# A change to a kernel

A Trainium2 kernel in raw Bass. Each change is traced through the code before it is run; then its result is given, and at the end why.

## The inputs

From the reference program:

~~~python
D_MODEL = 1024
BATCH = 1
SEQ = 256
DEPTH = 1
NORM_EPS = 1e-5
GLA_HEADS = 4
GLA_DK = 128
GLA_DV = 256
GLA_GATE_RANK = 16
GLA_TAU = 16.0
GLA_CHUNK = 64
SWA_Q_HEADS = 16
SWA_KV_HEADS = 2
SWA_GROUP = SWA_Q_HEADS // SWA_KV_HEADS
SWA_HEAD_DIM = 64
SWA_WINDOW = 128
ROPE_THETA = 10000.0
N_EXPERTS = 32
TOP_K = 4
D_FF = D_MODEL
SWIGLU_LIMIT = 7.0
SWIGLU_ALPHA = 1.702
MOE_BLOCK = 256
SPLIT_SIZES = (
    GLA_HEADS * GLA_DK,
    GLA_HEADS * GLA_DK,
    GLA_HEADS * GLA_DV,
    GLA_HEADS * GLA_DV,
    GLA_GATE_RANK,
    SWA_Q_HEADS * SWA_HEAD_DIM,
    SWA_KV_HEADS * SWA_HEAD_DIM,
    SWA_KV_HEADS * SWA_HEAD_DIM,
    D_MODEL,
    D_MODEL,
)
D_IN = sum(SPLIT_SIZES)
kernel_name = "hybrid_gla_swa_sink_moe"
_drawn_inputs = setup_inputs
def setup_inputs(seed: int = 0) -> dict:
    key = jax.random.key(seed)
    ks = jax.random.split(key, 20)
    f32 = jnp.float32
    L = DEPTH
    def nrm(k, shape, scale):
        return jax.random.normal(k, shape, f32) * scale
    return {
        "x": nrm(ks[0], (BATCH, SEQ, D_MODEL), 1.0),
        "g_mix": 1.0 + nrm(ks[1], (L, D_MODEL), 0.02),
        "w_in": nrm(ks[2], (L, D_MODEL, D_IN), D_MODEL ** -0.5),
        "b_in": nrm(ks[3], (L, D_IN), 0.02),
        "w_gla_gate": nrm(ks[4], (L, GLA_GATE_RANK, GLA_HEADS * GLA_DK), GLA_GATE_RANK ** -0.5),
        "b_gla_gate": nrm(ks[5], (L, GLA_HEADS * GLA_DK), 0.5),
        "g_gla_head": 1.0 + nrm(ks[6], (L, GLA_DV), 0.02),
        "w_gla_out": nrm(ks[7], (L, GLA_HEADS * GLA_DV, D_MODEL), (GLA_HEADS * GLA_DV) ** -0.5),
        "sinks": nrm(ks[8], (L, SWA_Q_HEADS), 1.0),
        "w_swa_out": nrm(ks[9], (L, SWA_Q_HEADS * SWA_HEAD_DIM, D_MODEL), (SWA_Q_HEADS * SWA_HEAD_DIM) ** -0.5),
        "w_out": nrm(ks[10], (L, D_MODEL, D_MODEL), D_MODEL ** -0.5),
        "g_ffn": 1.0 + nrm(ks[11], (L, D_MODEL), 0.02),
        "w_router": nrm(ks[12], (L, D_MODEL, N_EXPERTS), D_MODEL ** -0.5),
        "b_router": nrm(ks[13], (L, N_EXPERTS), 0.01),
        "w_e1": nrm(ks[14], (L, N_EXPERTS, D_MODEL, 2 * D_FF), D_MODEL ** -0.5),
        "b_e1": nrm(ks[15], (L, N_EXPERTS, 2 * D_FF), 0.01),
        "w_e2": nrm(ks[16], (L, N_EXPERTS, D_FF, D_MODEL), D_FF ** -0.5),
        "b_e2": nrm(ks[17], (L, N_EXPERTS, D_MODEL), 0.01),
        "g_final": 1.0 + nrm(ks[18], (D_MODEL,), 0.02),
    }
def setup_inputs(seed=0):
    import zlib
    import numpy as np
    out = dict(_drawn_inputs(seed))
    spreads = {}
    factors = {'g_gla_head': 3.36, 'sinks': 3.502, 'b_e1': 8.0, 'b_e2': 8.0, 'g_final': 2.907}
    for name, (base, spread) in spreads.items():
        noise = np.random.default_rng([zlib.crc32(name.encode()), seed]).standard_normal(out[name].shape)
        drawn = base * np.exp(spread * noise) if base else spread * noise
        out[name] = __import__('jax').numpy.asarray(drawn.astype(out[name].dtype))
    for name, factor in factors.items():
        out[name] = (out[name] * factor).astype(out[name].dtype)
    return out
~~~

## The kernel

This version passes the check below. Parts that the changes do not touch are left out, as marked.

~~~python
from contextlib import ExitStack
import numpy as np
import concourse.bass as bass
from concourse import mybir
ALU = mybir.AluOpType
ACT = mybir.ActivationFunctionType
F32 = mybir.dt.float32
F32R = mybir.dt.float32r
BF16 = mybir.dt.bfloat16
U32 = mybir.dt.uint32
I32 = mybir.dt.int32
AX_X = mybir.AxisListType.X
P = 128
D = 1024
SEQ = 256
TT = SEQ // P
KT = D // P
# ... lines 18 to 23 left out
QH, HD = 16, 64
KVW = 256
HALF = HD // 2
QSCALE = HD ** -0.5
# ... lines 28 to 30 left out
NE = 32
TOPK = 4
SLOTS = 64
PASSES = SEQ // SLOTS
LIMIT = 7.0
ALPHA = 1.702
FT = D // P
BW = 512
NSLOT = 16
SLOTW = 2048
RING0 = 10
W_SLOTS = [1, 2, 4, 6, 8]
H_SLOTS = [3, 5, 7, 9]
HTL_SLOT = 0
CHW = 2 * SLOTW
NCHUNK = NSLOT // 2
CH1, CH2 = 4, 2
# ... lines 48 to 53 stand in the diff
NU = 2 * NB
KH = KT // 2
GATES_DONE = 2 * (BLOCKS.index("gb1") + 1)
SKVW = 384
TOKEN_MAJOR = {"sq0", "sq1", "skv", "gv0", "gv1", "gr0", "gr1", "wo0", "wo1"}
BIAS_ROWS = ["sq0", "sq1", "skv", "gv0", "gv1", "gr0", "gr1"]
NPJ = 3
# ... lines 61 to 64 left out
T_ID = 0
# ... lines 66 to 72 left out
T_THR = T_IOTA + SLOTS
T_HOT = T_THR + PASSES
NTAB = T_HOT + NE
def tables():
# ... lines 77 to 89 left out
    t[:, T_IOTA:T_IOTA + SLOTS] = np.arange(SLOTS)[None, :]
    t[:, T_THR:T_THR + PASSES] = np.arange(PASSES)[None, :] * SLOTS
# ... lines 92 to 94 left out
def program(nc, x, wblk, wskv, wgate, cv, rows, brow, tab, wrout, be1, be2, gfin, wexp, out):
    with ExitStack() as ctx:
        def sb(name, shape, dt=F32):
            return ctx.enter_context(nc.sbuf_tensor(name, shape, dt))
        def sem(name):
            return ctx.enter_context(nc.semaphore(name))
        shapes = {"HT": [P, KT, SEQ], "GV": [P, TT, D], "GR": [P, TT, D], "SQ": [P, TT, D], "SQR": [P, TT, D]}
        with ExitStack() as rounded:
            slots_R = [rounded.enter_context(nc.sbuf_tensor(f"slot{n}_R", [P, SLOTW], F32R)) for n in range(NSLOT)]
# ... lines 104 to 118 stand in the diff
        CV = sb("CV", [P, NCV])
        ROW = sb("ROW", [P, NROW])
        TAB = sb("TAB", [P, NTAB])
        WR = sb("WR", [P, KT, NE])
        BE1 = sb("BE1", [3 * NE, 2 * D], BF16)
        SM = sb("SM", [P, 168])
        NBI = sb("NBI", [P, 1], I32)
        tail = [RING0 * SLOTW]
        def in_tail(n):
            tail[0] += n
            assert tail[0] <= NSLOT * SLOTW
# ... lines 130 to 135 left out
        ident = TAB[:, T_ID:T_ID + P]
# ... lines 137 to 158 left out
        S_CNT, S_CMP, S_NP = small(152, 1), small(153, PASSES), small(157, 1)
        IDX = [sb(f"IDX{i}", [P, 8], U32) for i in range(TT)]
        RSR, DIAG = SIG[:, 0:SEQ], SIG[:, BW:BW + SEQ]
        def feature(t):
            return t[:].rearrange("p i d -> p (i d)").rearrange("p (k t) -> p k t", k=KT)
        def slot(s, rounded=False):
            return slots_R[s][:] if rounded else ring[:, s * SLOTW:(s + 1) * SLOTW]
        HTL, HTL_R = (slot(HTL_SLOT, r).rearrange("p (k t) -> p k t", k=KT) for r in (False, True))
# ... lines 167 to 171 left out
        HTf = HT[:].rearrange("p k t -> p (k t)")
        xn = GV
        xnT = HT
        GRf = GR[:].rearrange("p i d -> p (i d)")
        RK = GRf[:, 0:TT * 129].rearrange("p (i e) -> p i e", i=TT)
        GT_ = GRf[:, 264:264 + TT * NE].rearrange("p (i e) -> p i e", i=TT)
        LG = GRf[:, 328:328 + TT * NE].rearrange("p (i e) -> p i e", i=TT)
        MK = GRf[:, 392:392 + TT * NE].rearrange("p (i e) -> p i e", i=TT)
# ... lines 180 to 186 stand in the diff
        SQRf = SQR[:].rearrange("p i d -> p (i d)")
        SQf = SQ[:].rearrange("p i d -> p (i d)")
        XP = [a.bitcast(BF16).rearrange("p (i d) -> p i d", i=TT)
              for a in (SQRf[:, 0:D], SQRf[:, D:2 * D], GRf[:, D:2 * D])]
        REST = SQf.rearrange("p (i d) -> p i d", i=TT)
        XT = SQf[:, 0:512].rearrange("p (k c) -> p k c", k=KT)
        GLU, LIN, SGM = SQf[:, 512:1024], SQf[:, 1024:1536], SQf[:, 1536:2048]
        PTf = PTG[:].rearrange("p h b t -> p (h b t)")
        AT = PTf[:, 0:512]
        Y = PTf[:, 512:1024]
        SELG = PTf[:, 1024:1280].rearrange("p (i r c) -> p i r c", i=TT, r=2)
        SEL = PTf[:, 1280:1344].bitcast(BF16).rearrange("p (i c) -> p i c", i=TT)
        SELE = PTf[0:3 * NE, 1344:1376].bitcast(BF16)
        KDf = KD[:].rearrange("p i d -> p (i d)")
        KTf = KTT[:].rearrange("p g t -> p (g t)")
        MIX = [SIG[:, 0:BW], SIG[:, BW:D], KVf, KDf]
        GB = [PTf[:, 0:BW], PTf[:, BW:D], PTf[:, D:D + BW], KTf]
        SELT = BRW[:, 0, 0:SEQ]
        OUTB = GV
        PS = ctx.enter_context(nc.psum_tensor("PS", [P, 8, 512], F32))
        def bk(b, w=512, p=P):
            return PS[0:p, b, 0:w]
        x_in, ident_in, tab_in, cv_in, row_in = sem("x_in"), sem("ident_in"), sem("tab_in"), sem("cv_in"), sem("row_in")
        wg_in, wr_in, be1_in, be2_in, gfin_in = sem("wg_in"), sem("wr_in"), sem("be1_in"), sem("be2_in"), sem("gfin_in")
        unit_in = [sem(f"unit_in{q}") for q in range(len(W_SLOTS))]
        hi_ready = sem("hi_ready")
        lo_v, lo_p = sem("lo_v"), sem("lo_p")
        first_used = sem("first_used")
        bias_in = [sem(f"bias_in{q}") for q in range(2)]
        pj_full = [sem(f"pj_full{b}") for b in range(NPJ)]
        pj_free = [sem(f"pj_free{b}") for b in range(NPJ)]
        ssq0, var0, sd0 = sem("ssq0"), sem("var0"), sem("sd0")
        diag_ready, rsr_full, xt_full, ht_raw, ht_hi, ht_ready = (
            sem("diag_ready"), sem("rsr_full"), sem("xt_full"), sem("ht_raw"), sem("ht_hi"), sem("ht_ready"))
        lr_full, lr_ready, z_full, z_ready = sem("lr_full"), sem("lr_ready"), sem("z_full"), sem("z_ready")
        qrot_ready, qt_full, qt_ready = sem("qrot_ready"), sem("qt_full"), sem("qt_ready")
        krot_ready, kt_full, kt_ready = sem("krot_ready"), sem("kt_full"), sem("kt_ready")
        gate_neg, gate_sp, decay_in, decay_out = sem("gate_neg"), sem("gate_sp"), sem("decay_in"), sem("decay_out")
        gla_ops, gla_sc, gla_pt, gla_o, gla_sq, gla_var, gla_sd, gla_oa = (
            sem("gla_ops"), sem("gla_sc"), sem("gla_pt"), sem("gla_o"), sem("gla_sq"), sem("gla_var"), sem("gla_sd"), sem("gla_oa"))
        gla_zero = sem("gla_zero")
        gr_sig, gr_ready = sem("gr_sig"), sem("gr_ready")
        oat_full, oat_hi, oat_lo = sem("oat_full"), sem("oat_hi"), sem("oat_lo")
        obt_full, obt_hi, obt_lo = sem("obt_full"), sem("obt_hi"), sem("obt_lo")
        sw_s, sw_masked, sw_max, sw_exp = sem("sw_s"), sem("sw_masked"), sem("sw_max"), sem("sw_exp")
        sw_t, sw_ptA, sw_ptV, sw_o, sw_out = sem("sw_t"), sem("sw_ptA"), sem("sw_ptV"), sem("sw_o"), sem("sw_out")
        x_in1, lg_read = sem("x_in1"), sem("lg_read")
        rsf, xg_ready, out_a = sem("rsf"), sem("xg_ready"), sem("out_a")
        ht_lo_p, gr_half, be2_ready, ssqh, rp1, rp2 = (
            sem("ht_lo_p"), sem("gr_half"), sem("be2_ready"), sem("ssqh"), sem("rp1"), sem("rp2"))
        mix_ready, mix_hi, mix_lo = sem("mix_ready"), sem("mix_hi"), sem("mix_lo")
        ssq1, var1, sd1, xn_ready, xnT_full, xnT_ready, lg_full = (
            sem("ssq1"), sem("var1"), sem("sd1"), sem("xn_ready"), sem("xnT_full"), sem("xnT_ready"), sem("lg_full"))
# ... lines 240 to 245 stand in the diff
        y_ready, at_full, at_ready = sem("y_ready"), sem("at_full"), sem("at_ready")
        selg_ready, selT_full, selT_a, selT_b = sem("selg_ready"), sem("selT_full"), sem("selT_a"), sem("selT_b")
        sele_ready, xp1, rest1, xp2, xp3, be1_ready = (
            sem("sele_ready"), sem("xp1"), sem("rest1"), sem("xp2"), sem("xp3"), sem("be1_ready"))
        moe_done, xf_ready, ssqf, varf, sdf, out_ready, out_done = (
            sem("moe_done"), sem("xf_ready"), sem("ssqf"), sem("varf"), sem("sdf"), sem("out_ready"), sem("out_done"))
        scattered = sem("scattered")
        qt_cp, selg_raw, lin_ready = sem("qt_cp"), sem("selg_raw"), sem("lin_ready")
        dve_step, act_step = sem("dve_step"), sem("act_step")
# ... lines 255 to 261 left out
        def unit_width(u):
            return KH * (SKVW if BLOCKS[u // 2] == "skv" else BW)
# ... lines 264 to 266 left out
            n = sum(by_pool(m) == by_pool(u) for m in range(u + 1))
            eng.wait_ge(lo_p if by_pool(u) else lo_v, n + by_pool(u))
            if u == 0:
                eng.wait_ge(lo_p, 1)
        def landed(eng, u):
            fills = sum(w_slot(n) == w_slot(u) for n in range(u + 1))
            eng.wait_ge(unit_in[w_slot(u)], 16 * fills)
# ... lines 274 to 279 stand in the diff
            elif BLOCKS[u // 2] == "skv":
                eng.wait_ge(lr_full, 1)
            else:
                eng.wait_ge(pj_full[u % NPJ], u // NPJ + 1)
        def evacuated(eng, u):
            eng.wait_ge(pj_free[u % NPJ], u // NPJ + 1)
        @block.sync
        def _(sp):
            for i in range(TT):
                sp.dma_start(X[:, i, :], x[i * P:(i + 1) * P, :]).then_inc((x_in, x_in1)[i], 16)
            def bias(n):
                sp.dma_start(BRW[:, n % 2, :], brow[n:n + 1, :].partition_broadcast(P)).then_inc(bias_in[n % 2], 16)
            def first_chunk(c):
                s, dst = slot_of(c)
                if c == 0:
                    sp.wait_ge(gla_o, GH)
                    sp.wait_ge(sw_out, NGRP)
                if EARLY <= c < NCHUNK:
                    for n in (2 * s, 2 * s + 1):
                        if n in W_SLOTS:
# ... lines 300 to 307 stand in the diff
                if u >= len(W_SLOTS):
                    multiplied(sp, u - len(W_SLOTS))
                if BLOCKS[u // 2] == "skv":
                    sp.dma_start(w_unit(u), wskv[u % 2]).then_inc(unit_in[w_slot(u)], 16)
                else:
                    sp.dma_start(w_unit(u), wblk[u - 2 * (u >= 6)]).then_inc(unit_in[w_slot(u)], 16)
                if u == 0:
                    sp.dma_start(TAB[:, T_SWA:NTAB], tab[:, T_SWA:NTAB]).then_inc(tab_in, 16)
                if u in (1, 2):
                    bias(u - 1)
                for n in range(2, len(BIAS_ROWS)):
                    last = BLOCKS.index(BIAS_ROWS[n - 2])
                    if u == 2 * last + 7:
                        evacuated(sp, 2 * last)
                        evacuated(sp, 2 * last + 1)
                        bias(n)
                if u >= GATES_DONE + 2 and (u - GATES_DONE) % 2 == 0 and early < EARLY:
                    first_chunk(early)
                    early += 1
# ... lines 327 to 337 stand in the diff
            passes = sp.value_load(NBI[0:1, 0:1], min_val=1, max_val=PASSES)
            with sp.If(passes > 1):
                with sp.Fori(1, passes) as b:
                    with sp.Fori(0, NE // UNROLL) as i:
                        load_body(b * (NE // UNROLL) + i, i * UNROLL)
            for i in range(TT):
                sp.wait_ge(out_ready, i + 1)
                sp.dma_start(out[i * P:(i + 1) * P, BW:D], OUTB[:, i, BW:D]).then_inc(out_done, 16)
                if i == 0:
                    sp.wait_ge(out_a, 1)
                    sp.dma_start(out[0:P, 0:BW], OUTB[:, 0, 0:BW]).then_inc(out_done, 16)
            sp.wait_ge(out_done, 2 * 16 * TT)
        @block.gpsimd
        def _(pool):
# ... lines 352 to 356 left out
            pool.dma_start(ROW[:], rows.partition_broadcast(P)).then_inc(row_in, 16)
            pool.dma_start(WG[0:RANK, :], wgate).then_inc(wg_in, 16)
            pool.dma_start(WR[:], wrout).then_inc(wr_in, 16)
            def gr_finish(u):
                n, m = (u - 14) // 2, u % 2
                part = GR[:, m, n * BW:(n + 1) * BW]
                pool.wait_ge(gr_sig, u - 13)
                nc.gpsimd.tensor_tensor(part, part, SIG[:, m * BW:(m + 1) * BW], ALU.mult).then_inc(gr_half, 1)
# ... lines 365 to 368 left out
            for u in range(NU):
# ... lines 370 to 374 left out
                    pool.wait_ge(row_in, 16)
                if u in (19, 20):
                    gr_finish(u - 5)
                if u == 21:
                    gr_finish(16)
                    gr_finish(17)
                if u == 27:
# ... lines 382 to 393 stand in the diff
            pe.wait_ge(ident_in, 16)
            pe.wait_ge(x_in, 16)
            pe.wait_ge(x_in1, 16)
            for a in range(4):
                for q in range(4):
                    k, i = 2 * a + q // 2, q % 2
                    last = nc.tensor.transpose(PS[:, 4 + a, q * P:(q + 1) * P], X[:, i, k * P:(k + 1) * P], ident)
                last.then_inc(xt_full, 1)
                if a == 1:
                    pe.wait_ge(diag_ready, TT)
                    for i in range(TT):
                        last = mm(PS[:, 3, i * P:(i + 1) * P], TAB[:, T_ONE:T_ONE + P], DIAG[:, i * P:(i + 1) * P],
# ... lines 406 to 414 left out
            def dense(i, hooks={}):
# ... lines 416 to 418 left out
                w = KVW if name == "skv" else BW
                width = SKVW if name == "skv" else BW
                banks = []
                for kh in range(2):
# ... lines 423 to 425 left out
                    if name[:2] == "wo":
                        pe.wait_ge(mix_lo, 2 * (kh + 1))
                    def chain(dst, left, right):
                        for k in range(KH):
                            for a, b in ((0, 0), (1, 0), (0, 1)):
                                last = mm(dst, left(k, a), right(k, b), start=(kh == 0 and k == 0 and a + b == 0 and first),
                                          stop=(kh == 1 and k == KH - 1 and b == 1), skip_group_check=True)
                        return last
                    for half in range(2):
# ... lines 435 to 437 left out
                        first = True
                        if token:
                            last = chain(bk(b, w), lambda k, p: src[p][:, KH * kh + k, half * P:(half + 1) * P],
                                         lambda k, p: ws[p][:, k * width:k * width + w])
                        else:
                            for f in range(2):
                                first = f == 0
# ... lines 445 to 449 left out
                        elif half == 1 and name != "skv":
                            last.then_inc(first_used, 1)
                        if half == 1 and name == "skv":
                            first = True
                            last = chain(PS[:, 3, 0:SEQ], lambda k, p: ws[p][:, k * width + KVW:(k + 1) * width],
# ... lines 455 to 458 left out
            def transpose16(get_src, full):
                for a in range(4):
                    for q in range(4):
                        k, i = 2 * a + q // 2, q % 2
                        last = nc.tensor.transpose(PS[:, 4 + a, q * P:(q + 1) * P], get_src(i, k), ident)
                    last.then_inc(full, 1)
            def first_block():
                banks = [pj_bank(), pj_bank()]
                for u in range(2):
                    for a, b in ((0, 0), (1, 0), (0, 1)):
# ... lines 469 to 471 left out
                        elif a:
# ... lines 473 to 531 left out
            def values(n):
# ... lines 533 to 538 left out
                for hh in range(HG):
                    for st in range(i + 1):
                        last = mm(PS[:, 3, hh * HD:(hh + 1) * HD], PTS[:, n % 2, hh, st * P:(st + 1) * P],
                                  KVRAW[:, st, P + kv * HD:P + (kv + 1) * HD], start=(st == 0), stop=(st == i))
# ... lines 543 to 560 left out
            def gla_scores():
# ... lines 562 to 564 left out
                for h in range(GH):
                    w0, w1, w2 = (w[:, h * SEQ:(h + 1) * SEQ] for w in (W0, W1, W2))
                    gq, gk = GQT[:, h * SEQ:(h + 1) * SEQ], GKT[:, h * SEQ:(h + 1) * SEQ]
                    mm(PS[:, 4 + h, 0:P], w0[:, 0:P], w0[:, P:SEQ], start=True, stop=True)
                    for i in range(TT):
                        c = P + i * P
                        t0 = i * P
                        mm(PS[0:64, 4 + h, c:c + 64], w1[:, t0:t0 + 64], w1[:, t0 + 64:t0 + 128], start=True, stop=True)
                        for q in range(2):
                            s0 = t0 + 64 * q
                            mm(PS[64 * q:64 * q + 32, 4 + h, c + 64:c + 96], w2[:, s0:s0 + 32], w2[:, s0 + 32:s0 + 64],
                               start=True, stop=True)
                        for q in range(4):
                            s0 = t0 + 32 * q
                            last = mm(PS[32 * q:32 * q + 32, 4 + h, c + 96:c + 128], gk[:, s0:s0 + 32], gq[:, s0:s0 + 32],
                                      start=True, stop=True)
                last.then_inc(gla_sc, 1)
            def gla_output():
# ... lines 583 to 585 left out
                for h in range(GH):
                    v = slice(h * GDV, (h + 1) * GDV)
                    mm(PS[:, 4 + h, 0:GDV], PTG[:, h, 1, :], GV[:, 0, v], start=True, stop=True)
                    mm(PS[:, 4 + h, GDV:2 * GDV], PTG[:, h, 0, :], GV[:, 0, v], start=True, stop=False)
                    last = mm(PS[:, 4 + h, GDV:2 * GDV], PTG[:, h, 2, :], GV[:, 1, v], start=False, stop=True)
# ... lines 591 to 602 left out
            def new_x_t(n):
                for i in range(TT):
                    evacuated(pe, 2 * (NB - 2 + n) + i)
                    for k in range(KH * n, KH * (n + 1)):
                        q = 2 * (k % 2) + i
                        last = nc.tensor.transpose(PS[:, 4 + k // 2, q * P:(q + 1) * P], X[:, i, k * P:(k + 1) * P], ident)
                        if i == TT - 1 and k % 2 == 1:
                            last.then_inc(xnT_full, 1)
            def logits(n):
                if n == 0:
                    pe.wait_ge(xnT_ready, 2)
                for k in range(KH * n, KH * (n + 1)):
                    if k % 2 == 0:
                        pe.wait_ge(xnT_ready, k // 2 + 1)
                    for i in range(TT):
                        last = mm(PS[:, 4 + i, 0:NE], xnT[:, k, i * P:(i + 1) * P], WR[:, k, :],
                                  start=(k == 0), stop=(k == KT - 1))
                return last
# ... lines 621 to 627 stand in the diff
            residual(1, 0)
            tri, ones = TAB[:, T_TRI:T_TRI + P], TAB[:, T_ONE:T_ONE + P]
            pe.wait_ge(mask_ready, 1)
            mm(PS[:, 4, 0:NE], tri, MK[:, 0, :], start=True, stop=True)
            mm(PS[:, 4, NE:2 * NE], tri, MK[:, 1, :], start=True, stop=False)
            mm(PS[:, 4, NE:2 * NE], ones, MK[:, 0, :], start=False, stop=True)
# ... lines 634 to 640 stand in the diff
                        last = mm(PS[:, 7, k * SLOTS:(k + 1) * SLOTS], XP[n // TT][:, n % TT, k * P:(k + 1) * P],
                                  SEL[:, n % TT, :], start=(n == 0), stop=(n == 3 * TT - 1))
                last.then_inc(xg_full, 1)
            def scatter(i):
                for n in range(2):
                    rows = slice(n * SLOTS, (n + 1) * SLOTS)
                    last = mm(bk(2 * i + n), SELT[rows, i * P:(i + 1) * P], Y[rows, :],
                              start=False, stop=True, skip_group_check=True)
                return last
            def both_halves(b, lhsT, rhs, start, stop):
                for g in range(2):
                    last = mm(PS[g * SLOTS:(g + 1) * SLOTS, b, :], lhsT, rhs[:, g * 512:(g + 1) * 512],
                              start=start, stop=stop)
                return last
            pe.wait_ge(xp3, 1)
            pe.wait_ge(rp2, 1)
            pe.wait_ge(sel_ready, 1)
# ... lines 658 to 714 stand in the diff
            pe.wait_ge(selT_b, total + 1)
            for i in range(TT):
                scatter(i).then_inc(moe_done, 1)
        @block.scalar
        def _(act):
            fn = nc.scalar.activation
            steps = [0]
            def link(ins):
                steps[0] += 1
                ins.then_inc(act_step, 1)
                act.wait_ge(act_step, steps[0])
# ... lines 726 to 738 left out
            for i in range(TT):
                act.wait_ge((x_in, x_in1)[i], 16)
                fn(SQ[:, i, :], X[:, i, :], ACT.Square, accum_out=S_SS[:, i:i + 1]).then_inc(ssq0, 1)
# ... lines 742 to 754 left out
            def feature_major(i, dst, c, func):
                for half in range(2):
                    u = 2 * i + half
                    act.wait_ge(pj_full[u % NPJ], u // NPJ + 1)
                    for f in range(2):
                        n = 2 * half + f
                        last = fn(dst[half][:, f * SEQ:(f + 1) * SEQ], PS[:, u % NPJ, f * SEQ:(f + 1) * SEQ], func,
# ... lines 762 to 769 left out
            link(fn(W1, W0, ACT.Exp))
            fn(W1, W1, ACT.Ln, bias=1.0).then_inc(gate_sp, 1)
            feature_major(3, [GQT[:, c * BW:(c + 1) * BW] for c in range(2)], C_BQ, ACT.Identity)
            split(11)
            split(12)
            feature_major(4, [GKT[:, c * BW:(c + 1) * BW] for c in range(2)], C_BK, ACT.Identity)
# ... lines 776 to 792 left out
            def gr_sigmoid(u):
# ... lines 794 to 797 left out
                fn(SIG[:, m * BW:(m + 1) * BW], GR[:, m, n * BW:(n + 1) * BW], ACT.Sigmoid).then_inc(gr_sig, 1)
# ... lines 799 to 822 left out
            def high_t(dst, full, done):
                for a in range(4):
                    act.wait_ge(full, a + 1)
                    fn(dst[:, 2 * a:2 * a + 2, :], PS[:, 4 + a, :].rearrange("p (k t) -> p k t", k=2), ACT.Copy).then_inc(done, 1)
# ... lines 827 to 859 left out
            for u in range(2 * NB - 4, 2 * NB):
                n, i = (u - 2 * NB + 4) // 2, u % 2
                evacuated(act, u)
                fn(SQ[:, i, n * BW:(n + 1) * BW], X[:, i, n * BW:(n + 1) * BW], ACT.Square,
                   accum_out=S_SQ[:, 2 * i + n:2 * i + n + 1]).then_inc(ssq1, 1)
            act.wait_ge(var1, 1)
            fn(S_SD, S_VAR, ACT.Sqrt).then_inc(sd1, 1)
            for n, i in enumerate((1, 0)):
                act.wait_ge(xn_ready, n + 1)
                fn(XP[0][:, i, :], xn[:, i, :], ACT.Copy).then_inc(xp1, 1)
            act.wait_ge(rp1, 1)
            fn(XP[1][:, 1, :], REST[:, 1, :], ACT.Copy).then_inc(xp2, 1)
            act.wait_ge(rest1, 1)
            fn(XP[1][:, 0, :], REST[:, 0, :], ACT.Copy).then_inc(xp2, 1)
            for i in range(TT):
                act.wait_ge(top_ready, i + 1)
                fn(S_EG[i], S_V8[i][:, 0:TOPK], ACT.Exp, bias=S_NV[i], accum_out=S_ES4[i]).then_inc(eg_ready, 1)
            act.wait_ge(np_ready, 1)
            passes = act.value_load(NBI[0:1, 0:1], min_val=1, max_val=PASSES)
            with act.Fori(0, passes) as b:
                with act.Fori(0, NE) as e:
# ... lines 881 to 883 left out
                    act.wait_ge(at_full, done + 1)
                    fn(AT, bk(4), ACT.Copy).then_inc(at_ready, 1)
                    act.wait_ge(selT_full, done + 1)
                    act.wait_ge(scattered, done + 1)
                    fn(SELT[0:SLOTS, :], PS[0:SLOTS, 5, 0:SEQ], ACT.Copy).then_inc(selT_a, 1)
                    act.wait_ge(chunk_used, done * CH + CH)
                    fn(Y, bk(6), ACT.Copy).then_inc(y_ready, 1)
# ... lines 891 to 899 left out
            def first_half(i):
                act.wait_ge(rsf, i + 1)
                act.wait_ge(xg_ready, 2 * i + 1)
                fn(OUTB[:, i, 0:BW], X[:, i, 0:BW], ACT.Copy, scale=S_RS[:, i:i + 1]).then_inc(out_a, 1)
# ... lines 904 to 910 left out
            act.dma_start(out[P:2 * P, 0:BW], OUTB[:, 1, 0:BW]).then_inc(out_done, 16)
        @block.vector
        def _(dve):
            v = nc.vector
            steps = [0]
            def link(ins):
                steps[0] += 1
                ins.then_inc(dve_step, 1)
                dve.wait_ge(dve_step, steps[0])
# ... lines 920 to 929 left out
            for i in range(TT):
                v.tensor_scalar(DIAG[:, i * P:(i + 1) * P], ident, S_RS[:, i:i + 1], None, ALU.mult).then_inc(diag_ready, 1)
# ... lines 932 to 964 left out
            def token_major(u, dst, w, done=None):
# ... lines 966 to 969 left out
                v.tensor_tensor(dst, bk(u % NPJ, w), BRW[:, n % 2, 0:w], ALU.add).then_inc(pj_free[u % NPJ], 1)
# ... lines 971 to 1057 left out
            v.tensor_copy(KTT[:].rearrange("p g t -> p (g t)"), bk(3)).then_inc(kt_ready, 1)
# ... lines 1059 to 1098 left out
            for n in range(NGRP + 2):
                u = 10 + n
                evac = u % 2 == 1 and u < 18
                if evac:
                    dst, c = (GV, (u - 10) // 2 * BW) if u < 14 else (GR, (u - 14) // 2 * BW)
# ... lines 1104 to 1156 left out
            for i in (13, 14):
                for half in range(2):
# ... lines 1159 to 1161 left out
                    v.tensor_tensor(MIX[c], bk(u % NPJ), MIX[c], ALU.mult).then_inc(pj_free[u % NPJ], 1)
                biases(i - 13)
                rest(2 * i + 6)
            def mix_rest(c):
                dve.wait_ge(mix_hi, c + 1)
                v.tensor_tensor(MIX2[1][:, 2 * c:2 * c + 2, :].rearrange("p k t -> p (k t)"), MIX[c],
                                MIX2[0][:, 2 * c:2 * c + 2, :].bitcast(F32).rearrange("p k t -> p (k t)"),
                                ALU.subtract).then_inc(mix_lo, 1)
            for i in (15, 16):
                for half in range(2):
# ... lines 1172 to 1174 left out
                    v.tensor_tensor(GB[c], bk(u % NPJ), GB[c], ALU.mult).then_inc(pj_free[u % NPJ], 1)
# ... lines 1176 to 1179 left out
                if i == 15:
                    biases(2)
                    v.memset(Y, 0.0).then_inc(y_ready, 1)
                    rest(36)
            v.memset(SELT[0:SLOTS, :], 0.0).then_inc(selT_a, 1)
            v.memset(SELT[SLOTS:P, :], 0.0).then_inc(selT_b, 1)
            gffn = col(C_GFFN, KT)
            for i in (17, 18):
                for m in range(TT):
                    u = 2 * i + m
                    xs = X[:, m, (i - 17) * BW:(i - 16) * BW]
                    dve.wait_ge(pj_full[u % NPJ], u // NPJ + 1)
                    v.tensor_tensor(xs, bk(u % NPJ), xs, ALU.add).then_inc(pj_free[u % NPJ], 1)
                if i == 18:
                    dve.wait_ge(ssq1, 2 * TT)
                    link(v.tensor_reduce(S_SS, S_SQ.rearrange("p (i n) -> p i n", i=TT), AX_X, ALU.add))
                    v.tensor_scalar(S_VAR, S_SS, 1.0 / D, EPS, ALU.mult, ALU.add).then_inc(var1, 1)
# ... lines 1197 to 1201 left out
            link(v.reciprocal(S_RS, S_SD))
            def norm(i):
                v.tensor_scalar(xn[:, i, :], X[:, i, :], S_RS[:, i:i + 1], None, ALU.mult).then_inc(xn_ready, 1)
            norm(1)
            dve.wait_ge(lg_full, 1)
# ... lines 1207 to 1214 left out
            link(last)
# ... lines 1216 to 1218 left out
            link(last)
            for i in range(TT):
                last = v.tensor_copy(S_IF[i], IDX[i][:])
            link(last)
            top = [P, TT, TOPK, NE]
            experts = TAB[:, T_IOTA:T_IOTA + NE].unsqueeze(1).unsqueeze(1).broadcast_to(top)
            indices = SM[:, 114:114 + 8 * TT].rearrange("p (i k) -> p i k", i=TT)[:, :, 0:TOPK]
            link(v.tensor_tensor(OH, experts, indices.unsqueeze(3).broadcast_to(top), ALU.is_equal))
            v.tensor_reduce(MK, OH.rearrange("p i k e -> p i e k"), AX_X, ALU.add).then_inc(mask_ready, 1)
            dve.wait_ge(xp1, 2)
            v.tensor_tensor(REST[:, 0, :], xn[:, 0, :], XP[0][:, 0, :], ALU.subtract).then_inc(rest1, 1)
            dve.wait_ge(mask_ready, 1)
            link(v.tensor_scalar(BIG, MK, -1e6, 1e6, ALU.mult, ALU.add))
            dve.wait_ge(rank_full, 1)
            link(v.tensor_tensor(RK[:, :, 0:NE], BIG, PS[:, 4, 0:TT * NE].rearrange("p (i e) -> p i e", i=TT), ALU.add))
            iota = TAB[:, T_IOTA:T_IOTA + SLOTS].unsqueeze(1).broadcast_to([P, TT, SLOTS])
            iota2 = TAB[:, T_IOTA:T_IOTA + SLOTS].unsqueeze(1).unsqueeze(1).broadcast_to([P, TT, 2, SLOTS])
            def spread(a):
                return a.broadcast_to([P, a.shape[1], SLOTS])
            def spread2(a):
                return a.unsqueeze(3).broadcast_to([P, TT, 2, SLOTS])
            def hot(a):
                return TAB[0:3 * NE, a].broadcast_to([3 * NE, SLOTS])
            v.tensor_tensor(SEL, iota, spread(RK[:, :, 0:1]), ALU.is_equal).then_inc(sel_ready, 1)
            v.tensor_copy(SELE, hot(slice(T_HOT, T_HOT + 1))).then_inc(sele_ready, 1)
            dve.wait_ge(xp2, 2)
            v.tensor_tensor(XP[2][:, 0, :], REST[:, 0, :], XP[1][:, 0, :], ALU.subtract).then_inc(xp3, 1)
            v.memset(RK[:, :, PASSES * NE:PASSES * NE + 1], 1e6)
            for b in range(1, PASSES):
                last = v.tensor_scalar(RK[:, :, b * NE:(b + 1) * NE], RK[:, :, 0:NE], float(-b * SLOTS), None, ALU.add)
            link(last)
            link(v.tensor_reduce(S_CNT, PS[:, 4, 2 * NE:3 * NE], AX_X, ALU.max))
            link(v.tensor_scalar(S_CMP, TAB[:, T_THR:T_THR + PASSES], S_CNT, None, ALU.is_lt))
            link(v.tensor_reduce(S_NP, S_CMP, AX_X, ALU.add))
            v.tensor_copy(NBI[:], S_NP).then_inc(np_ready, 1)
            x_bank = PS[:, 7, :].rearrange("p (k c) -> p k c", k=KT)
            dve.wait_ge(xg_full, 1)
            v.tensor_tensor(XT, x_bank, spread(gffn.unsqueeze(2)), ALU.mult).then_inc(xt_ready, 1)
            dve.wait_ge(eg_ready, TT)
            for i in range(TT):
                last = v.reciprocal(S_RG[i], S_ES4[i])
            link(last)
            for i in range(TT):
                last = v.tensor_scalar(S_GT[i], S_EG[i], S_RG[i], None, ALU.mult)
            link(last)
            gates = SM[:, 144:144 + 4 * TT].rearrange("p (i k) -> p i k", i=TT)
            link(v.tensor_tensor(OG, OH, gates.unsqueeze(3).broadcast_to(top), ALU.mult))
            link(v.tensor_reduce(GT_, OG.rearrange("p i k e -> p i e k"), AX_X, ALU.add))
            dve.wait_ge(xp3, 1)
            dve.wait_ge(rp2, 1)
            v.memset(LIN, 0.0).then_inc(act_ready, 1)
            dve.wait_ge(np_ready, 1)
            passes = dve.value_load(NBI[0:1, 0:1], min_val=1, max_val=PASSES)
            with dve.Fori(0, passes) as b:
                with dve.Fori(0, NE) as e:
                    done = b * NE + e
                    dve.wait_ge(chunk_used, done * CH + 1)
                    v.tensor_tensor(SEL, iota, spread(RK[:, :, bass.ds(done + 1, 1)]), ALU.is_equal).then_inc(sel_ready, 1)
                    v.tensor_tensor(SELG, iota2, spread2(RK[:, :, bass.ds(done, 1)]), ALU.is_equal).then_inc(selg_raw, 1)
                    v.tensor_copy(SELE, hot(bass.ds(T_HOT + (e + 1) % NE, 1))).then_inc(sele_ready, 1)
                    dve.wait_ge(selg_raw, done + 1)
                    v.tensor_tensor(SELG, SELG, spread2(GT_[:, :, bass.ds(e, 1)]), ALU.mult).then_inc(selg_ready, 1)
                    dve.wait_ge(chunk_used, done * CH + CH1)
                    dve.wait_ge(act_ready, done + 1)
                    v.tensor_scalar(GLU, bk(4), LIMIT, None, ALU.min).then_inc(glu_ready, 1)
                    v.tensor_scalar(LIN, bk(5), -LIMIT, LIMIT, ALU.max, ALU.min).then_inc(u_read, 1)
                    dve.wait_ge(glu_ready, done + 1)
                    dve.wait_ge(u_read, done + 1)
                    v.scalar_tensor_tensor(LIN, LIN, 1.0, GLU, ALU.add, ALU.mult).then_inc(lin_ready, 1)
                    dve.wait_ge(lin_ready, done + 1)
                    dve.wait_ge(sgm_ready, done + 1)
                    v.tensor_tensor(LIN, LIN, SGM, ALU.mult).then_inc(act_ready, 1)
                    dve.wait_ge(xg_full, done + 2)
                    v.tensor_tensor(XT, x_bank, spread(gffn.unsqueeze(2)), ALU.mult).then_inc(xt_ready, 1)
                    dve.wait_ge(selT_full, done + 1)
                    dve.wait_ge(scattered, done + 1)
                    v.tensor_copy(SELT[SLOTS:P, :], PS[SLOTS:P, 5, 0:SEQ]).then_inc(selT_b, 1)
            dve.wait_ge(gfin_in, 16)
            for i in range(TT):
                dve.wait_ge(moe_done, i + 1)
                for n in range(2):
                    dve.wait_ge(ssqf, 2 * i + max(n, i) + 1)
                    if n == 1 - i:
                        link(v.tensor_tensor(S_SS[:, i:i + 1], S_SQ[:, 2 * i:2 * i + 1], S_SQ[:, 2 * i + 1:2 * i + 2], ALU.add))
                        v.tensor_scalar(S_VAR[:, i:i + 1], S_SS[:, i:i + 1], 1.0 / D, EPS, ALU.mult, ALU.add).then_inc(varf, 1)
                    v.tensor_tensor(X[:, i, n * BW:(n + 1) * BW], bk(2 * i + n), SIG[:, n * BW:(n + 1) * BW],
# ... lines 1305 to 1309 left out
                v.tensor_scalar(OUTB[:, i, BW:D], X[:, i, BW:D], S_RS[:, i:i + 1], None, ALU.mult).then_inc(out_ready, 1)
def kernel(**inputs):
# ... lines 1312 to 1314 left out
    x = f["x"].reshape(SEQ, D)
# ... lines 1316 to 1324 left out
    def columns(name):
        if name[:2] in ("gl", "sw", "wo"):
            w = f[{"gl": "w_gla_out", "sw": "w_swa_out", "wo": "w_out"}[name[:2]]][0]
            n = int(name[-1]) * BW
            return w[:, n:n + BW]
        n = at[name[:2]] + (int(name[2]) * BW if len(name) > 2 else 0)
        return w_in[:, n:n + BW]
# ... lines 1332 to 1375 left out
~~~

## The check

Each version is built for the chip and then run in the instruction-level simulator with its race detector on. The run must end, and the outputs must be finite and agree with the reference within bounds. A version can fail by a data race, a semaphore race, a deadlock, NaN or inf, wrong values, a read of memory that it has not written, or a refusal by the build. The simulator fills memory that was never written with NaN and refuses most reads of bytes that still belong to an earlier tile. The race detector takes semaphore waits and drains, with what follows from them, as order. Queue order serves between TensorE's matmuls and transposes, except in the row-tile case below; on another engine it does not order a compute instruction's write after an earlier compute instruction's read, whatever the distance. It also counts as data races, when nothing orders them, two engines on one PSUM bank and 32-partition quadrant, reads included; two matmuls from different row tiles of one tiling mode into one bank and quadrant; and two Pool instructions in which different Q7 cores both read or both write the same 16 partitions, the cores being counted from each operand's start partition. A wait on an engine's compute instruction covers its earlier compute instructions. Most reads of SBUF or PSUM bytes last written under another tensor's name are refused, padding included.

## Change 1, to the kernel above

~~~diff
--- before.py
+++ after.py
@@ -48,6 +48,8 @@
 CH = CH1 + CH2
 UNROLL = 4
 EARLY = (NSLOT - RING0) // 2
+EXTRA = 2
+HELD = NCHUNK + EXTRA
 BLOCKS = ["sq0", "sq1", "skv", "gq", "gk", "gv0", "gv1", "gr0", "gr1", "ga0", "ga1", "gb0", "gb1",
           "glao0", "glao1", "swao0", "swao1", "wo0", "wo1"]
 NB = len(BLOCKS)
@@ -104,15 +106,17 @@
             HT_R, GV_R, GR_R, SQ_R, SQR_R = [
                 rounded.enter_context(nc.sbuf_tensor(name + "_R", shape, F32R)) for name, shape in shapes.items()]
         ring = sb("ring", [P, NSLOT * SLOTW])
-        HT = sb("HT", shapes["HT"])
-        GV = sb("GV", shapes["GV"])
+        EXT0 = sb("EXT0", [P, CHW])
+        HT = EXT0[:, 0:SLOTW].rearrange("p (k t) -> p k t", k=KT)
+        GV = EXT0[:, SLOTW:CHW].rearrange("p (i d) -> p i d", i=TT)
         GR = sb("GR", shapes["GR"])
         SQ = sb("SQ", shapes["SQ"])
         SQR = sb("SQR", shapes["SQR"])
-        X = sb("X", [P, TT, D])
-        SIG = sb("SIG", [P, D])
-        KVRAW = sb("KVRAW", [P, TT, KVW])
-        KD = sb("KD", [P, TT, 4 * HD])
+        EXT1 = sb("EXT1", [P, CHW])
+        X = EXT1[:, 0:SLOTW].rearrange("p (i d) -> p i d", i=TT)
+        SIG = EXT1[:, SLOTW:SLOTW + D]
+        KVRAW = EXT1[:, SLOTW + D:SLOTW + D + TT * KVW].rearrange("p (i d) -> p i d", i=TT)
+        KD = EXT1[:, CHW - TT * 4 * HD:CHW].rearrange("p (i d) -> p i d", i=TT)
         KTT = sb("KTT", [P, 2, SEQ])
         PTG = sb("PTG", [P, GH, 3, P])
         BRW = sb("BRW", [P, 2, BW])
@@ -180,7 +184,7 @@
         OH = GRf[:, 456:456 + TT * TOPK * NE].rearrange("p (i k e) -> p i k e", i=TT, k=TOPK)
         BIG = GRf[:, 712:712 + TT * NE].rearrange("p (i e) -> p i e", i=TT)
         KVf = KVRAW[:].rearrange("p i d -> p (i d)")
-        OG = KVf[:, 0:TT * TOPK * NE].rearrange("p (i k e) -> p i k e", i=TT, k=TOPK)
+        OG = OH
         BE1R = HTf[0:NE, :]
         BE2R = HTf[NE:2 * NE, 0:D].rearrange("p (g w) -> p g w", g=2)
         BE2 = BRW[0:3 * NE, :, SEQ:2 * SEQ].bitcast(BF16)
@@ -240,6 +244,8 @@
         top_ready, eg_ready, mask_ready, rank_full, gat_ready, gatT_full, gatT_ready, np_ready = (
             sem("top_ready"), sem("eg_ready"), sem("mask_ready"), sem("rank_full"), sem("gat_ready"), sem("gatT_full"), sem("gatT_ready"), sem("np_ready"))
         slot_in = [sem(f"slot_in{s}") for s in range(NCHUNK)]
+        ext_in = [sem(f"ext_in{n}") for n in range(EXTRA)]
+        resid_done = sem("resid_done")
         chunk_used = sem("chunk_used")
         sel_ready, xg_full, xt_ready = sem("sel_ready"), sem("xg_full"), sem("xt_ready")
         u_read, glu_ready, sgm_ready, act_ready = sem("u_read"), sem("glu_ready"), sem("sgm_ready"), sem("act_ready")
@@ -274,6 +280,8 @@
         def slot_of(c):
             s = (RING0 // 2 + c) % NCHUNK
             return s, ring[:, s * CHW:(s + 1) * CHW]
+        def refill(c):
+            return slot_of(c - EXTRA)
         def multiplied(eng, u):
             if u % 2 == 0:
                 eng.wait_ge(first_used, u // 2 + 1)
@@ -300,8 +308,6 @@
                             multiplied(sp, NU - len(W_SLOTS) + W_SLOTS.index(n))
                         elif n in H_SLOTS:
                             multiplied(sp, NU - len(H_SLOTS) + H_SLOTS.index(n))
-                if c >= NCHUNK:
-                    sp.wait_ge(chunk_used, c - NCHUNK + 1)
                 sp.dma_start(dst, wexp[c]).then_inc(slot_in[s], 16)
             early = 0
             for u in range(NU):
@@ -327,11 +333,23 @@
             assert early == EARLY
             def load_body(turn, e0):
                 for c in range(UNROLL * CH):
-                    s, dst = slot_of(c)
+                    s, dst = refill(c)
                     sp.wait_ge(chunk_used, turn * (UNROLL * CH) + c - NCHUNK + 1)
                     sp.dma_start(dst, wexp[e0 * CH + c]).then_inc(slot_in[s], 16)
-            for c in range(EARLY, UNROLL * CH):
+            for c in range(EARLY, NCHUNK):
                 first_chunk(c)
+            sp.wait_ge(lg_full, 1)
+            sp.wait_ge(xp1, 2)
+            sp.wait_ge(rest1, 1)
+            sp.wait_ge(rp1, 1)
+            sp.dma_start(EXT0[:], wexp[NCHUNK]).then_inc(ext_in[0], 16)
+            sp.wait_ge(resid_done, 1)
+            sp.wait_ge(ssq1, 2 * TT)
+            sp.dma_start(EXT1[:], wexp[NCHUNK + 1]).then_inc(ext_in[1], 16)
+            for c in range(HELD, UNROLL * CH):
+                s, dst = refill(c)
+                sp.wait_ge(chunk_used, c - (HELD if c < HELD + NCHUNK else NCHUNK) + 1)
+                sp.dma_start(dst, wexp[c]).then_inc(slot_in[s], 16)
             with sp.Fori(1, NE // UNROLL) as i:
                 load_body(i, i * UNROLL)
             sp.wait_ge(np_ready, 1)
@@ -382,12 +400,12 @@
                     multiplied(pool, GATES_DONE - 1)
                     pool.dma_start(BE1R, be1).then_inc(be1_in, 16)
                     pool.dma_start(BE2R, be2.rearrange("e (g w) -> e g w", g=2)).then_inc(be2_in, 16)
-            pool.wait_ge(mix_lo, 4)
-            pool.dma_start(SIG[:], gfin.partition_broadcast(P)).then_inc(gfin_in, 16)
             pool.wait_ge(xp1, 1)
             nc.gpsimd.tensor_tensor(REST[:, 1, :], xn[:, 1, :], XP[0][:, 1, :], ALU.subtract).then_inc(rp1, 1)
             pool.wait_ge(xp2, 1)
             nc.gpsimd.tensor_tensor(XP[2][:, 1, :], REST[:, 1, :], XP[1][:, 1, :], ALU.subtract).then_inc(rp2, 1)
+            pool.wait_ge(chunk_used, HELD)
+            pool.dma_start(SIG[:], gfin.partition_broadcast(P)).then_inc(gfin_in, 16)
         @block.tensor
         def _(pe):
             mm = nc.tensor.matmul
@@ -621,7 +639,7 @@
             pe.wait_ge(wr_in, 16)
             dense(NB - 1, {(0, 1): [lambda: new_x_t(0)], (1, 0): [lambda: logits(0)]})
             def residual(i, n):
-                mm(bk(2 * i + n), ident, X[:, i, n * BW:(n + 1) * BW], start=True, stop=True, skip_group_check=True)
+                return mm(bk(2 * i + n), ident, X[:, i, n * BW:(n + 1) * BW], start=True, stop=True, skip_group_check=True)
             new_x_t(1)
             residual(0, 0)
             logits(1).then_inc(lg_full, 1)
@@ -634,7 +652,7 @@
             mm(PS[:, 4, 2 * NE:3 * NE], ones, MK[:, 0, :], start=True, stop=False)
             mm(PS[:, 4, 2 * NE:3 * NE], ones, MK[:, 1, :], start=False, stop=True).then_inc(rank_full, 1)
             residual(0, 1)
-            residual(1, 1)
+            residual(1, 1).then_inc(resid_done, 1)
             def gather():
                 for k in range(KT):
                     for n in range(3 * TT):
@@ -658,57 +676,67 @@
             gather()
             pe.wait_ge(be1_ready, 1)
             pe.wait_ge(be2_ready, 1)
+            def expert(turn, j):
+                e = turn * UNROLL + j
+                first = isinstance(turn, int)
+                def chunk(c):
+                    n = j * CH + c
+                    s, data = slot_of(n) if first and n < NCHUNK else refill(n)
+                    if first and n < NCHUNK:
+                        pe.wait_ge(slot_in[s], 16)
+                    elif first and n < HELD:
+                        pe.wait_ge(ext_in[n - NCHUNK], 16)
+                        data = (EXT0, EXT1)[n - NCHUNK][:]
+                    else:
+                        pe.wait_ge(slot_in[s], turn * 48 + 16 * ((n - EXTRA) // NCHUNK + 1))
+                    return data
+                pe.wait_ge(sele_ready, e + 1)
+                pe.wait_ge(selT_a, e + 1)
+                pe.wait_ge(selT_b, e + 1)
+                for n in range(2):
+                    both_halves(4 + n, SELE, BE1[:, n * D:(n + 1) * D], True, False)
+                pe.wait_ge(xt_ready, e + 1)
+                for c in range(CH1):
+                    w = chunk(c)
+                    for kk in range(2):
+                        k = 2 * c + kk
+                        for n in range(2):
+                            last = both_halves(4 + n, XT[:, k, :], w[:, (2 * kk + n) * D:(2 * kk + n + 1) * D],
+                                               False, k == KT - 1)
+                    if c == 0:
+                        pe.wait_ge(y_ready, e + 1)
+                        for g in range(2):
+                            last = mm(PS[g * SLOTS:(g + 1) * SLOTS, 6, :], SELE, BE2[:, g, :], start=True, stop=False)
+                    last.then_inc(chunk_used, 1)
+                pe.wait_ge(sel_ready, e + 2)
+                gather()
+                pe.wait_ge(selg_ready, e + 1)
+                pe.wait_ge(u_read, e + 1)
+                for i in range(TT):
+                    last = nc.tensor.transpose(PS[:, 5, i * P:(i + 1) * P], SELG[:, i], ident)
+                last.then_inc(selT_full, 1)
+                scatter(0)
+                pe.wait_ge(act_ready, e + 2)
+                for q in range(4):
+                    last = nc.tensor.transpose(PS[:, 4, q * P:(q + 1) * P], LIN[:, q * P:(q + 1) * P], ident)
+                last.then_inc(at_full, 1)
+                scatter(1).then_inc(scattered, 1)
+                pe.wait_ge(at_ready, e + 1)
+                for c in range(CH2):
+                    w = chunk(CH1 + c)
+                    for kk in range(4):
+                        f = 4 * c + kk
+                        o = (2 * (f % 4) + f // 4) * SLOTS
+                        last = both_halves(6, AT[:, o:o + SLOTS], w[:, kk * D:(kk + 1) * D],
+                                           False, f == FT - 1)
+                    last.then_inc(chunk_used, 1)
+            for j in range(UNROLL):
+                expert(0, j)
             pe.wait_ge(np_ready, 1)
             passes = pe.value_load(NBI[0:1, 0:1], min_val=1, max_val=PASSES)
-            with pe.Fori(0, passes) as b:
-                with pe.Fori(0, NE // UNROLL) as it:
-                    turn = b * (NE // UNROLL) + it
-                    for j in range(UNROLL):
-                        e = turn * UNROLL + j
-                        def chunk(c):
-                            s, data = slot_of(j * CH + c)
-                            pe.wait_ge(slot_in[s], turn * 48 + 16 * ((j * CH + c) // NCHUNK + 1))
-                            return data
-                        pe.wait_ge(sele_ready, e + 1)
-                        pe.wait_ge(selT_a, e + 1)
-                        pe.wait_ge(selT_b, e + 1)
-                        for n in range(2):
-                            both_halves(4 + n, SELE, BE1[:, n * D:(n + 1) * D], True, False)
-                        pe.wait_ge(xt_ready, e + 1)
-                        for c in range(CH1):
-                            w = chunk(c)
-                            for kk in range(2):
-                                k = 2 * c + kk
-                                for n in range(2):
-                                    last = both_halves(4 + n, XT[:, k, :], w[:, (2 * kk + n) * D:(2 * kk + n + 1) * D],
-                                                       False, k == KT - 1)
-                            if c == 0:
-                                pe.wait_ge(y_ready, e + 1)
-                                for g in range(2):
-                                    last = mm(PS[g * SLOTS:(g + 1) * SLOTS, 6, :], SELE, BE2[:, g, :], start=True, stop=False)
-                            last.then_inc(chunk_used, 1)
-                        pe.wait_ge(sel_ready, e + 2)
-                        gather()
-                        pe.wait_ge(selg_ready, e + 1)
-                        pe.wait_ge(u_read, e + 1)
-                        for i in range(TT):
-                            last = nc.tensor.transpose(PS[:, 5, i * P:(i + 1) * P], SELG[:, i], ident)
-                        last.then_inc(selT_full, 1)
-                        scatter(0)
-                        pe.wait_ge(act_ready, e + 2)
-                        for q in range(4):
-                            last = nc.tensor.transpose(PS[:, 4, q * P:(q + 1) * P], LIN[:, q * P:(q + 1) * P], ident)
-                        last.then_inc(at_full, 1)
-                        scatter(1).then_inc(scattered, 1)
-                        pe.wait_ge(at_ready, e + 1)
-                        for c in range(CH2):
-                            w = chunk(CH1 + c)
-                            for kk in range(4):
-                                f = 4 * c + kk
-                                o = (2 * (f % 4) + f // 4) * SLOTS
-                                last = both_halves(6, AT[:, o:o + SLOTS], w[:, kk * D:(kk + 1) * D],
-                                                   False, f == FT - 1)
-                            last.then_inc(chunk_used, 1)
+            with pe.Fori(1, passes * (NE // UNROLL)) as turn:
+                for j in range(UNROLL):
+                    expert(turn, j)
             total = passes * NE
             pe.wait_ge(y_ready, total + 1)
             pe.wait_ge(selT_a, total + 1)
~~~

### Trace

1. The hunks in order.
 - Constants: `EXTRA = 2`, `HELD = 10`.
 - `EXT0` becomes one tensor holding HT and GV. `EXT1` holds X, SIG, KVRAW and KD.
 - `OG` moves from KVRAW onto `OH`.
 - New semaphores `ext_in[0..1]` and `resid_done`; new helper `refill(c)`.
 - `first_chunk` loses its `chunk_used` wait.
 - SP loads chunks 0..7 to the ring, 8 and 9 to EXT0 and EXT1, and 10..23 by `refill`.
 - Pool: the SIG load moves behind `chunk_used >= HELD`, and the `mix_lo` wait goes.
 - PE: `residual` returns its matmul, and the last one increments `resid_done`.
 - PE: the first four experts are unrolled ahead of `pe.wait_ge(np_ready, 1)`, and the rest run in one Fori.

2. Sizes. EXT0 is 2*2048 = 4096 floats, which is HT 2048 plus GV 2048. EXT1 holds X 2048, SIG 1024, KVRAW 2*256 = 512 and KD 2*256 = 512, which is 4096. Order and total equal the old allocations, so the `_R` aliases keep their addresses and there is no growth. The views are contiguous slices.

3. Does the slot rotation hold? `slot_of(c)` gives s = (5+c)%8.
 - Chunk 10 goes to `slot_of(8)`, s = 5, where chunk 0 lay. Its wait is 10-10+1 = 1, so chunk 0 is used.
 - Chunk 17 waits for 8, and its slot held chunk 7.
 - Chunk 18 waits for 18-8+1 = 11, and its slot held chunk 10.
 - Turn 1, c = 0 is chunk 24: `slot_of(-2)`, s = 3. Chunk 16 lay in `slot_of(14)`, s = 3, and the wait is 24-7 = 17. This is right.

4. Do the fill counts agree? Slot s = 5 is filled by chunks 0, 10 and 18, reaching 16, 32 and 48. PE waits 16 at n = 0, 16*(8//8+1) = 32 at n = 10, and 16*(16//8+1) = 48 at n = 18. For turn 1, c = 0, slot 3 has had chunks 6, 16 and 24, so 48; the formula gives 48 + 16*(-1+1) = 48. At c = 2, slot 5's fourth fill is 64, and the formula gives 48+16. The last turn, 7 of a single pass, at c = 23 waits 336+48 = 384 = 16*24; that slot has its first fill, two more in turn 0 and 21 in turns 1..7, which is 24. The counts close.

5. Is EXT0 free when chunk 8 lands? Its readers late in life are `logits` on xnT (`lg_full`), ACT copies of xn (`xp1` 2), DVE `REST[:, 0, :]` (`rest1`) and Pool `REST[:, 1, :]` (`rp1`). SP waits for all four. The bias reads from `HTf` by `biases` precede `rest1` on DVE. OUTB writes come after `moe_done` or later, past chunk 8's use.

6. Is EXT1 free when chunk 9 lands? X is read by PE residuals (`resid_done`), ACT squares (`ssq1` 4), and `norm` (before `xn_ready`, hence before `xp1` 2). SIG, KVf and KDf as MIX are read by ACT and DVE before `mix_lo`, which the wo block follows; its X additions precede the squares. OG no longer sits there. The in-place `OG = OH` write follows `dve.wait_ge(mask_ready, 1)`, which covers MK's read of OH. The gfin load into SIG waits `chunk_used >= 10`, after chunk 9's matmuls. These close.

7. Pool without `mix_lo`. Its subtraction waits `xp1`, which follows `xn_ready`, which DVE signals after every `mix_rest`. The order survives transitively. SP's wait for `rp1` needs only `xp1`, so no cycle forms with the chunk loads.

8. What went with the moved `pe.wait_ge(np_ready, 1)`? Before, it stood between `be2_ready` and the first expert. Now `expert(0, 0)` runs first. Its waits in order are `sele_ready` 1, `selT_a` 1 and `selT_b` 1. Then it issues
`both_halves(4 + n, SELE, BE1[:, n * D:(n + 1) * D], True, False)`
which writes PSUM banks 4 and 5 on all 128 partitions. Only after that does it wait `xt_ready` 1.

9. Who still uses bank 4 then? The ranks and counts from `residual`'s neighbours lie in `PS[:, 4, 0:3*NE]`. DVE reads ranks for RK before `sel_ready`, which PE waits for. DVE also runs
`link(v.tensor_reduce(S_CNT, PS[:, 4, 2 * NE:3 * NE], AX_X, ALU.max))`.
In DVE order: `sel_ready` inc, `sele_ready` inc, `xp3` inc, RK memset, three RK shifts, link, the S_CNT read, S_CMP, S_NP, `np_ready` inc, then `xg_full` wait and `xt_ready` inc.

10. Does any wait passed by PE cover the S_CNT read? `xp3`, `sel_ready` and `sele_ready` are incremented before it. `rp2` comes from Pool, which waited only `xp1` and `xp2`; ACT's xp2 copies hang on `rp1` and `rest1`, all earlier. `be1_ready` and `be2_ready` belong to the bias preparation; their increments are in lines left out, but the DVE lines from the `xp3` increment through S_CNT to the loop are all printed and hold none. `selT_a` and `selT_b` 1 are the SELT memsets, earlier still. `xt_ready` and `np_ready` would cover it, and both now stand after the bank 4 write.

11. Could the intervening gather close it? It is 8*6 = 48 matmuls into bank 7, which only takes time. DVE does not signal PE through it; DVE waits `xg_full` after S_CNT. The Trainium skill's PSUM page says TensorE writes and VectorE reads on one bank and quadrant must be semaphore-guarded, since the hardware does not arbitrate. The reader and writer share not only bank 4 but columns 64..95, and the start=True matmul overwrites the counts.

12. Remaining places. Bank 5's earlier contents are logits, read before `mask_ready`, so that bank is ordered. `y_ready` is awaited before bank 6 and guards it from the second expert on; in the first, DVE's reads of bank 6 come before `mask_ready`. `sel_ready` 2 in `expert(0, 0)` comes from DVE's loop, which needs only `np_ready`, so PE running ahead does not deadlock.

13. Weighing. The ring arithmetic, EXT0 and EXT1 handovers and Pool's move hold. The bank 4 write in the first unrolled expert has no order against DVE's S_CNT read on any schedule. If timing were unlucky the count would also be wrong, but the unordered pair is met first. A data race is forecast.

Verdict before the run: it fails with a data race (chance of passing: 4 in 100).

### Result

The version failed with a data race.

~~~text
PsumBankConflict: PSUM bank conflict (core 0): PE WRITE(PS) and the earlier DVE READ(PS) both use PSUM bank 4, partitions 0-31, and nothing orders them: the earlier instruction is DVE instruction #275 and engine PE is only synchronized with DVE instructions through #270.
Prior Instruction I-4773 : DVE TensorReduce wait:S[dve_step]>=73 out=[dt.float32@SM_set+152:[[168, 128], [1, 1]]] in=[dt.float32@PS_set+2112:[[4096, 128], [1, 32]]] op=AluOpType.max axis=AxisListType.X  update:S[dve_step]++1
Current Instruction I-2762 :  PE Matmult wait:S[selT_b]>=1 out=[dt.float32@PS_set+2048:[[4096, 64], [1, 512]]] in=[dt.bfloat16@BE1_set:[[2048, 96], [1, 512]], dt.bfloat16@PTG_set+2688:[[3072, 96], [1, 64]]] start_tensor_calc=True stop_tensor_calc=False tile_size=(128, 64) tile_position=(0, 0) 
~~~

## Trying a fix

Steps 8 to 10 found it. DVE #275 is the `S_CNT` reduce (PS+2112, bank 4 column 64); #270 is the `xp3` increment; the PE write at 2048 is `both_halves(4, ...)`. The repair must restore `np_ready` before `expert(0, 0)`; one wait there covers all four.

~~~diff
--- before.py
+++ after.py
@@ -731,7 +731,7 @@
                                            False, f == FT - 1)
                     last.then_inc(chunk_used, 1)
+            pe.wait_ge(np_ready, 1)
             for j in range(UNROLL):
                 expert(0, j)
-            pe.wait_ge(np_ready, 1)
             passes = pe.value_load(NBI[0:1, 0:1], min_val=1, max_val=PASSES)
             with pe.Fori(1, passes * (NE // UNROLL)) as turn:
~~~

`np_ready` is incremented by the `NBI` copy, behind the linked `S_CNT` read, so the first write of bank 4 is ordered after it. DVE reaches that increment without needing an expert, so no cycle forms. The `value_load` stays behind the same wait. The unrolled experts, held chunks and refills stay as they are, and their recounted waits close. What remains is a hidden fault around EXT0 or EXT1 in left-out lines. Chance of passing: 88 in 100.

The patched version passed the check.

The run confirms that the race is gone and that no fault which the check reports hid behind it on the executed paths; the patched version was not run on a chip. The patch cures the fault. "The repair must restore `np_ready`" is too strong: any PE wait that covers the `S_CNT` read would do. It gives up the overlap of the first expert's bias matmuls with the `S_CMP`, `S_NP` and `NBI` steps. The unrolling stays.

## Why change 1 failed

The deciding rule, from the skill's PSUM page, is that two engines on one bank and quadrant need a semaphore between them. Before the change, `pe.wait_ge(np_ready, 1)` in front of the first expert supplied that order.

A chip is exposed too: the page says a collision raises an error and can return wrong read data, and a write that lands first replaces the counts. Whether the gather usually delays the write enough is not run.

The trace in hindsight. Steps 8 to 10 decided it and hold. Step 11 rightly refused the gather as order. Recounted: refill waits 1, 8, 11 and 17, slot 3 at 48, last-turn count 24 × 16 = 384, gather 8 × 6 = 48; all agree.

One reason in step 12 is false: the `sel_ready` 2 increment in DVE's loop does not need only `np_ready`. DVE also waits `xg_full`, `eg_ready`, `xp3` and `rp2` before the loop, and `dve.wait_ge(chunk_used, done * CH + 1)` inside it. PE supplies `xg_full` 1 and `chunk_used` 1 before it waits `sel_ready` 2, so the conclusion that these waits do not deadlock stands.

The patched version keeps the slot rotation and the EXT0 and EXT1 handovers, which settles those doubts for the simulator. Steps 5, 6 and 10 rested in part on left-out lines, among them the `biases` body and the increments of `be1_ready` and `be2_ready`. The message confirms that none of those increments covered the read.

To carry over. When a wait is moved later, list every access on another engine that it covered, and check that some other order still puts each one before the first conflicting access that now precedes the wait. In PSUM any access by two engines to one bank and quadrant conflicts, reads included.
